# A change to a kernel

A Trainium2 kernel in raw Bass for eight cores. Each change is traced through the code before it is run; then its result is given, and at the end why.

## The inputs

From the reference program:

~~~python
D_MODEL = 1024
BATCH = 8
SEQ = 2048
DEPTH = 2
DEC_BATCH = 128
DEC_SEQ = 8
PAST_LEN = 16384
PAGE_SIZE = 128
N_MIXERS = 2
N_RET_LAYERS = (DEPTH + 1) // 2
N_SWA_LAYERS = DEPTH // 2
RET_HEADS = 4
RET_DK = D_MODEL // RET_HEADS
RET_DV = 2 * D_MODEL // RET_HEADS
RET_CHUNK = 128
ROPE_BASE = 10000.0
SWA_HEADS = 16
SWA_KV_HEADS = 2
SWA_HEAD_DIM = 64
SWA_GROUP = SWA_HEADS // SWA_KV_HEADS
WINDOW = 128
SWA_QKV_WIDTH = (SWA_HEADS + 2 * SWA_KV_HEADS) * SWA_HEAD_DIM
D_FF = -(-8 * D_MODEL // (3 * 256)) * 256
RMS_EPS = 1e-6
GN_EPS = 1e-6
NEG_INF = -1e30
kernel_name = "hybrid_retention_swa_sink_decoder_step"
def setup_inputs(seed: int = 0) -> dict:
    key = jax.random.key(seed)
    ks = jax.random.split(key, 24)
    f32 = jnp.float32
    nr, ns = N_RET_LAYERS, N_SWA_LAYERS
    def w(k, shape, fan_in):
        return jax.random.normal(k, shape, f32) * (fan_in ** -0.5)
    return {
        "x_prompt": jax.random.normal(ks[0], (BATCH, SEQ, D_MODEL), f32),
        "x_sample": jax.random.normal(ks[1], (DEC_BATCH, DEC_SEQ, D_MODEL), f32),
        "state_ret": 0.5 * jax.random.normal(ks[2], (nr, DEC_BATCH, RET_HEADS, RET_DK, RET_DV), f32),
        "cache_swa_k": jax.random.normal(ks[3], (ns, DEC_BATCH, WINDOW, SWA_KV_HEADS, SWA_HEAD_DIM), f32),
        "cache_swa_v": jax.random.normal(ks[4], (ns, DEC_BATCH, WINDOW, SWA_KV_HEADS, SWA_HEAD_DIM), f32),
        "ret_w_q": w(ks[5], (nr, D_MODEL, RET_HEADS * RET_DK), D_MODEL),
        "ret_w_k": w(ks[6], (nr, D_MODEL, RET_HEADS * RET_DK), D_MODEL),
        "ret_w_v": w(ks[7], (nr, D_MODEL, RET_HEADS * RET_DV), D_MODEL),
        "ret_w_g": w(ks[8], (nr, D_MODEL, RET_HEADS * RET_DV), D_MODEL),
        "ret_w_o": w(ks[9], (nr, RET_HEADS * RET_DV, D_MODEL), RET_HEADS * RET_DV),
        "swa_w_qkv": w(ks[10], (ns, D_MODEL, SWA_QKV_WIDTH), D_MODEL),
        "swa_b_qkv": 0.02 * jax.random.normal(ks[11], (ns, SWA_QKV_WIDTH), f32),
        "swa_w_o": w(ks[12], (ns, SWA_HEADS * SWA_HEAD_DIM, D_MODEL), SWA_HEADS * SWA_HEAD_DIM),
        "swa_b_o": 0.02 * jax.random.normal(ks[13], (ns, D_MODEL), f32),
        "swa_sinks": 0.5 * jax.random.normal(ks[14], (ns, SWA_HEADS), f32),
        "norm_mix": 1.0 + 0.02 * jax.random.normal(ks[15], (DEPTH, D_MODEL), f32),
        "norm_ffn": 1.0 + 0.02 * jax.random.normal(ks[16], (DEPTH, D_MODEL), f32),
        "ffn_w1": w(ks[17], (DEPTH, D_MODEL, D_FF), D_MODEL),
        "ffn_w3": w(ks[18], (DEPTH, D_MODEL, D_FF), D_MODEL),
        "ffn_w2": w(ks[19], (DEPTH, D_FF, D_MODEL), D_FF),
        "norm_final": 1.0 + 0.02 * jax.random.normal(ks[20], (D_MODEL,), f32),
    }
~~~

## The kernel

This version passes the check below. Parts that the changes do not touch are left out, as marked.

~~~python
import contextlib
import numpy as np
import concourse.bass as bass
import concourse.mybir as mybir
from concourse.bass_utils import run_bass_kernel_spmd
F32 = mybir.dt.float32
BF16 = mybir.dt.bfloat16
AF = mybir.ActivationFunctionType
ALU = mybir.AluOpType
NCORES = 8
D = 1024
KC = 8
SEQ = 2048
TT = 512
NPT = SEQ // TT
NS = 128
NB = 16
DS = 8
PAST = 16384
DFF = 2816
NF = DFF // 128
RH = 4
EPS = 1e-6
WSLOT = 2048
FH = NF // 2
NEG = -1e30
NWL = 6
NWF = 4
class Buf:
    __slots__ = ("name", "excl", "const", "w", "rs", "tw", "tr")
    def __init__(self, name, excl=False, const=False, pending=None):
        self.name = name
        self.excl = excl
        self.const = const
        self.w = None
        self.rs = dict(pending) if pending else {}
        self.tw = (0.0, "sp")
        self.tr = {}
class Sched:
    ENG = ("pe", "act", "dve", "pool", "sp")
    def __init__(self):
        self.ops = []
        self.cnt = {e: 0 for e in self.ENG}
        self.dcount = {}
        self.sig = set()
        self.cur = []
        self.free = {e: 0.0 for e in self.ENG}
        self.dfree = 0.0
    def op(self, eng, fn, r=(), w=(), dur=0.2, dsem=None):
        self.cur.append((eng, fn, tuple(r), tuple(w), dsem, dur))
    def take(self):
        c = self.cur
        self.cur = []
        return c
    def flush(self):
        self.commit(self.take())
    def commit(self, ops):
        self.sim(ops, True)
        for (eng, fn, r, w, dsem, dur) in ops:
            self.place(eng, fn, r, w, dsem)
# ... lines 61 to 122 left out
    def lat(self, src, eng):
        if src == eng:
            return 0.0 if eng == "pe" else 0.1
        return 0.28 if src == "pe" else 0.2
# ... lines 127 to 130 left out
        def need(key, val):
            if deps.get(key, -1) < val:
                deps[key] = val
# ... lines 134 to 173 left out
    def emit(self, nc, es):
        handles = {"pe": nc.tensor, "act": nc.scalar, "dve": nc.vector, "pool": nc.gpsimd, "sp": nc.sync}
        sems = {e: es.enter_context(nc.semaphore("s_" + e)) for e in self.ENG}
        dsems = {n: es.enter_context(nc.semaphore("d_" + n)) for n in self.dcount}
# ... lines 178 to 201 left out
def _gammas():
    h = np.arange(RH, dtype=np.float64)
    return 1.0 - np.exp2(-(5.0 + h))
# ... lines 205 to 229 left out
def _ref_rope():
    try:
        import jax
        import jax.numpy as jnp
        with jax.default_device(jax.devices("cpu")[0]):
            half = 128
            inv = 1.0 / (10000.0 ** (jnp.arange(half, dtype=jnp.float32) / half))
            pos = jnp.concatenate([jnp.arange(SEQ), PAST + (jnp.arange(NS) % DS)])
            ang = pos.astype(jnp.float32)[:, None] * inv[None, :]
            return np.asarray(jnp.cos(ang), np.float32).T, np.asarray(jnp.sin(ang), np.float32).T
    except Exception:
        f = np.float32
        half = 128
        inv = (f(1.0) / (f(10000.0) ** (np.arange(half, dtype=f) / f(half)))).astype(f)
        pos = np.concatenate([np.arange(SEQ), PAST + (np.arange(NS) % DS)]).astype(f)
        ang = (pos[:, None] * inv[None, :]).astype(f).astype(np.float64)
        return np.cos(ang).astype(f).T, np.sin(ang).astype(f).T
_CONST_CACHE = {}
CF_ID = 0
CF_KD = 128
CF_KDS = 132
CF_MC = 136
CF_MCS = 140
CF_EP = 144
CF_EPS = 148
CF_KZM = 152
CF_N = 156
CB_ID = 0
CB_ONES = 128
CB_CUR = 256
CB_NEW = 384
CB_QZM = 512
CB_MPR = 1024
CB_MSM = 1536
CB_N = 2048
SP_G = 0
SP_BQ = 40
SP_BK = 48
SP_BO = 49
SP_SINK = 57
SP_BKV = 77
SP_N = 77 + 256
def _consts():
    if "c" in _CONST_CACHE:
        return _CONST_CACHE["c"]
    i = np.arange(128)
    _, qdec_p, kdec_p, cd_p = _ref_decay(128)
    _, qdec_s, kdec_s, cd_s = _ref_decay(DS)
    cf = np.zeros((128, CF_N), np.float64)
    cf[:, CF_ID:CF_ID + 128] = np.eye(128)
    for h in range(RH):
        qp = qdec_p[:, h].astype(np.float64)
        qs = qdec_s[i % DS, h].astype(np.float64)
        cf[:, CF_KD + h] = kdec_p[:, h] / 16.0
        cf[:, CF_KDS + h] = kdec_s[i % DS, h] / 16.0
        cf[:, CF_MC + h] = 1.0 / qp / 16.0
        cf[:, CF_MCS + h] = 1.0 / qs / 16.0
        cf[:, CF_EP + h] = EPS / qp / qp
        cf[:, CF_EPS + h] = EPS / qs / qs
    for r in range(4):
        cf[:, CF_KZM + r] = (i % 32) // 8 == r
    ident = np.eye(128)
    ones = np.ones((128, 128))
    cur = (i[:, None] <= i[None, :]).astype(np.float64)
    same = (i[:, None] // DS) == (i[None, :] // DS)
    new = (same & ((i[None, :] % DS) >= (i[:, None] % DS))).astype(np.float64)
    qzm = np.zeros((128, 4, 128))
    for r in range(4):
        qzm[:, r, :] = ((i % 32) // 8 == r)[None, :]
    kk = np.arange(256)[None, :]
    qq = i[:, None]
    ok = np.where(kk < 128, kk > qq, kk - 128 <= qq)
    mpr = np.where(ok, 0.0, NEG)
    msm = np.full((128, 512), NEG)
    ti = (i % DS)[:, None]
    msm[:, 0:128] = np.where(np.arange(128)[None, :] > ti, 0.0, NEG)
    msm[:, 248:248 + DS] = np.where(np.arange(DS)[None, :] <= ti, 0.0, NEG)
    cb = np.concatenate([ident, ones, cur, new, qzm.reshape(128, -1), mpr, mpr, msm], axis=1)
    cosT, sinT = _ref_rope()
    rope = np.stack([cosT, sinT]).astype(np.float32)
    _CONST_CACHE["c"] = (cf.astype(np.float32), cb.astype(np.float32), rope, (cd_p, cd_s))
    return _CONST_CACHE["c"]
def _unit_list():
    u = []
    for h in range(RH):
        u.append((("q", h), "wq", slice(0, D), slice(h * 256, (h + 1) * 256)))
        u.append((("k", h), "wk", slice(0, D), slice(h * 256, (h + 1) * 256)))
        for n_ in ("v", "g"):
            for p_ in range(2):
                u.append(((n_, h, p_), "w" + n_, slice(p_ * 512, (p_ + 1) * 512), slice(h * 512, (h + 1) * 512)))
        for half in range(2):
            u.append((("wo", half, h), "wo", slice(h * 512, (h + 1) * 512), slice(half * 512, (half + 1) * 512)))
    for i in range(4):
        u.append((("q1", i), "wq1", slice(0, D), slice(i * 256, (i + 1) * 256)))
        u.append((("wo1", i), "wo1", slice(0, D), slice(i * 256, (i + 1) * 256)))
    u.append((("kv",), "wkv", slice(0, D), slice(0, 256)))
    for l in range(2):
        for i in range(12):
            f0, nf = _fpair(i)
            for n_ in ("w1", "w3"):
                u.append(((n_, l, i), n_ + str(l), slice(0, D), slice(f0 * 128, (f0 + nf) * 128)))
        for fh in range(2):
            for dm in range(8):
                u.append((("w2", l, fh, dm), "w2" + str(l), slice(fh * FH * 128, (fh + 1) * FH * 128), slice(dm * 128, (dm + 1) * 128)))
    return u
def _fpair(i):
    j = i % 6
    return (i // 6) * FH + 2 * j, 2 if j < 5 else 1
def _dim(s):
    return s.stop - s.start
class Arena:
    def __init__(self, t, cols):
        self.t = t
        self.cols = cols
        self.off = 0
        self.cur = []
        self.pending = {}
    def reset(self):
        for b in self.cur:
            if b.w is not None:
                k, v = b.w
                if self.pending.get(k, -1) < v:
                    self.pending[k] = v
            for k, v in b.rs.items():
                if self.pending.get(k, -1) < v:
                    self.pending[k] = v
        self.cur = []
        self.off = 0
    def buf(self, name):
        b = Buf(name, pending=self.pending)
        self.cur.append(b)
        return b
    def alloc(self, name, shape, dt):
        n = 1
        for s in shape[1:]:
            n *= s
        nb = n * (2 if dt == F32 else 1)
        nb = (nb + 15) // 16 * 16
        assert self.off + nb <= self.cols, (name, self.off, nb, self.cols)
        v = self.t[:, self.off:self.off + nb]
        self.off += nb
        if dt == F32:
            v = v.bitcast(F32)[:, :n]
        else:
            v = v[:, :n]
        if len(shape) == 3:
            v = v.rearrange("p (a b) -> p a b", a=shape[1])
        elif len(shape) == 4:
            v = v.rearrange("p (a b c) -> p a b c", a=shape[1], b=shape[2])
        elif len(shape) == 5:
            v = v.rearrange("p (a b c d) -> p a b c d", a=shape[1], b=shape[2], c=shape[3])
        return v
class Ctx:
    pass
class Pool:
    def __init__(self, ids):
        self.ids = list(ids)
        self.k = 0
        self.held = set()
    def take(self, hold=False):
        for _ in range(len(self.ids)):
            i = self.ids[self.k % len(self.ids)]
            self.k += 1
            if i not in self.held:
                if hold:
                    self.held.add(i)
                return i
        raise RuntimeError("no psum bank")
    def free(self, i):
        self.held.discard(i)
def build_program():
    nc = bass.Bass("TRN2", target_bir_lowering=False)
    def din(name, shape):
        return nc.dram_tensor(name, list(shape), F32, kind="ExternalInput").ap()
    def dout(name, shape):
        return nc.dram_tensor(name, list(shape), F32, kind="ExternalOutput").ap()
# ... lines 406 to 408 left out
    NU = len(ulist)
# ... lines 410 to 427 left out
    wbd = nc.dram_tensor("wbd", [NU, 128, WSLOT], BF16, kind="Internal").ap()
    smpd = nc.dram_tensor("smpd", [RH, 128, 1664], BF16, kind="Internal").ap()
    es = contextlib.ExitStack()
    with es:
        def sb(name, shape, dt):
            return es.enter_context(nc.sbuf_tensor(name, list(shape), dt))
# ... lines 434 to 437 left out
        cb = sb("cbt", [128, CB_N], BF16)
# ... lines 439 to 442 left out
        kT1 = sb("kT1", [128, 128 + TT], BF16)
        v1 = sb("v1", [128, 5, 2, 66], BF16)
# ... lines 445 to 448 left out
        LCOLS, FCOLS, GCOLS = 24832, 7680, 10880
# ... lines 450 to 452 left out
        banks = [es.enter_context(nc.psum_tensor(f"pb{i}", [128, 512], F32)) for i in range(8)]
# ... lines 454 to 459 left out
        def body(planL, planF, totals):
            dry = planL is None
            S = Sched()
# ... lines 463 to 475 left out
            AL, AF_, AG = Arena(arL, LCOLS), Arena(arF, FCOLS), Arena(arG, GCOLS)
            def width(ap):
                n = 1
                for k_ in ap.shape[1:]:
                    n *= k_
                return n
            def mm(out, lhsT, rhs, start, stop, r, w):
                n = width(out)
                d = 0.51 if rhs is ident_f else max(0.062, n * 0.000422)
                S.op("pe", lambda e: e.matmul(out, lhsT, rhs, start=start, stop=stop), r, w, d)
            def pc(n):
                pass
            def tr(out, in_, ident, r, w):
                S.op("pe", lambda e: e.transpose(out, in_, ident), r, w, 0.08)
            def actd(out, bias, scale):
                return 0.186 + width(out) * 0.000833 + (0 if isinstance(bias, float) else 0.093) + (0 if isinstance(scale, float) else 0.093)
            def act(out, in_, func, r, w, bias=0.0, scale=1.0):
                S.op("act", lambda e: e.activation(out=out, in_=in_, func=func, bias=bias, scale=scale), r, w, actd(out, bias, scale))
            def actacc(out, in_, func, r, w, bias, scale, acc):
                S.op("act", lambda e: e.activation(out=out, in_=in_, func=func, bias=bias, scale=scale, accum_out=acc), r, w,
                     0.2 + actd(out, bias, scale))
            def dved(n):
                return 0.155 + n * 0.00104
            def tt(out, in0, in1, op, r, w, eng="dve"):
                S.op(eng, lambda e: e.tensor_tensor(out=out, in0=in0, in1=in1, op=op), r, w, dved(width(out)))
            def stt(out, in0, scalar, in1, op0, op1, r, w):
                S.op("dve", lambda e: e.scalar_tensor_tensor(out=out, in0=in0, scalar=scalar, in1=in1, op0=op0, op1=op1), r, w, dved(width(out)))
            def ts(out, in0, s1, s2, op0, op1, r, w):
                S.op("dve", lambda e: e.tensor_scalar(out=out, in0=in0, scalar1=s1, scalar2=s2, op0=op0, op1=op1), r, w, dved(width(out)))
            def cp(out, in_, r, w):
                S.op("dve", lambda e: e.tensor_copy(out=out, in_=in_), r, w, dved(width(out)))
            def rmax(out, in_, r, w):
                S.op("dve", lambda e: e.tensor_reduce(out=out, in_=in_, axis=mybir.AxisListType.X, op=ALU.max), r, w, dved(width(in_)))
            def recip(out, in_, r, w):
                S.op("dve", lambda e: e.reciprocal(out=out, in_=in_), r, w, 0.165)
            def dma(eng, out, in_, r, w, sem):
                n = 1
                for k_ in in_.shape:
                    n *= k_
                S.op(eng, lambda e: e.dma_start(out=out, in_=in_), r, w, n * 4e-6 / 0.29 * (0.5 if sem[0] in "hb" and sem != "b" else 1.0), dsem=sem)
            def memset(eng, ap, val, w):
                S.op(eng, lambda e: e.memset(ap, val), (), w, dved(width(ap)))
            class Ring:
                def __init__(self, nm, slots, plan):
                    self.nm = nm
                    self.t = slots
                    self.b = [Buf("w" + nm) for _ in slots]
                    self.plan = plan
                    self.k = 0
                    self.rel = 0
                    self.loaded = 0
# ... lines 527 to 562 left out
                def done(self, n=1):
                    self.rel += n
                    self.fill()
            first = {}
            fresh = set()
            RL, RF = Ring("L", wrL, planL), Ring("F", wrF, planF)
# ... lines 569 to 573 left out
            PL, PF = Pool([0, 1, 2, 3]), Pool([4, 5, 6])
            P1 = Pool([0, 1, 2, 3, 4, 5, 6])
            PN = Pool([7])
            P9 = Pool([0, 1, 2, 3, 4, 5, 6, 7])
            PF4 = Pool([4, 5, 6, 7])
            def pb(P, hold=False):
                i = P.take(hold)
                return banks[i], bankb[i], i
# ... lines 582 to 591 left out
            def load_x(t):
                cx = pcx[t % 2]
                for kc in range(KC):
                    dma("sp" if t < 2 else "pool", cx.xT[:, kc, :], xin_p[kc][:, t * TT:(t + 1) * TT], [], [cx.xb[kc]], f"x{t}{kc}")
            def load_rope(t):
                dma("sp", rope[:, :, :], rope_d[:, :, t * TT:(t + 1) * TT].rearrange("c p t -> p c t"), [], [ropeb], "rope")
            def gain(gi, kc):
                return sp[:, SP_G + gi * 8 + kc:SP_G + gi * 8 + kc + 1]
            def rsq(v, y, t, scal, bufs):
                ts(t.bitcast(I32), v.bitcast(I32), 1, None, ALU.logical_shift_right, ALU.bypass, bufs, bufs)
                ts(y.bitcast(I32), t.bitcast(I32), -1, 0x5F376908, ALU.mult, ALU.add, bufs, bufs)
                for c_ in (-2 * 1.50087896, -8 * 1.50000057967):
                    if scal:
                        stt(t, y, v, y, ALU.mult, ALU.mult, bufs, bufs)
                    else:
                        tt(t, y, y, ALU.mult, bufs, bufs)
                        tt(t, t, v, ALU.mult, bufs, bufs)
                    stt(y, t, c_, y, ALU.add, ALU.mult, bufs, bufs)
            ncnt = [0]
            def norm(cx, gi, P, to_x=False, after=None):
                NT = cx.NT
# ... lines 613 to 618 left out
                def sqr(kc):
                    act(cx.hT[:, kc, :NT], cx.xT[:, kc, :NT], AF.Square, [cx.xb[kc]], [cx.hb[kc]])
# ... lines 621 to 652 left out
            def ffn(cxs, l, tanh, P, Ps=None):
                AF_.reset()
                loc = []
                for ci, cx in enumerate(cxs):
                    A = AF_ if ci == 0 else AG
# ... lines 658 to 723 left out
            def gn_gate(ob, obb, g_ap, gbuf, u_ap, ubuf, on_ap, onbuf, epc):
                si = scnt[0] % 6
                scnt[0] += 1
                st = stat[:, si, :]
                B = [statb[si]]
                S.op("dve", lambda e: e.bn_stats(out=st[:, 0:6], in_=ob), [obb], B, 0.7)
                S.op("dve", lambda e: e.bn_aggr(out=st[:, 6:8], in_=st[:, 0:6]), B, B, 0.18)
                v, y, t = st[:, 8:9], st[:, 9:10], st[:, 10:11]
                stt(on_ap, ob, st[:, 6:7], g_ap, ALU.subtract, ALU.mult, [obb, gbuf] + B, [onbuf])
                ts(v, st[:, 7:8], cf[:, epc:epc + 1], 256.0, ALU.add, ALU.mult, B + [cfb], B)
                rsq(v, y, t, True, B)
                act(u_ap, on_ap, AF.Copy, [onbuf] + B, [ubuf], scale=y)
            def layer0(cx, tile_i, P, rider=None, sfin=None, deep=False):
                NT = TT
# ... lines 738 to 770 left out
                def rot(a, b_, bb_, n, cs, sn, rb, dst, dstb):
                    if a == 0:
                        tt(tmp[:, 0, :n], b_[:, :n], cs, ALU.mult, [bb_, rb], [tmpb[0]])
                        tt(tmp[:, 2, :n], b_[:, :n], sn, ALU.mult, [bb_, rb], [tmpb[2]])
                    else:
                        tt(tmp[:, 1, :n], b_[:, :n], sn, ALU.mult, [bb_, rb], [tmpb[1]])
                        tt(tmp[:, 3, :n], b_[:, :n], cs, ALU.mult, [bb_, rb], [tmpb[3]])
                        tt(dst[0], tmp[:, 0, :n], tmp[:, 1, :n], ALU.subtract, [tmpb[0], tmpb[1]], [dstb[0]])
                        tt(dst[1], tmp[:, 2, :n], tmp[:, 3, :n], ALU.add, [tmpb[2], tmpb[3]], [dstb[1]])
                held = {}
                ctr = [0]
                def nstep():
                    ctr[0] += 1
                    return ctr[0]
# ... lines 785 to 810 left out
                def r_qk(hd, which, wu, wub):
                    sg, sgb = stg[hd % 2], stgb[hd % 2]
                    if which == 0:
                        d_, db_ = [sg[:, 0:128], sg[:, 128:256]], [sgb[0], sgb[1]]
                    else:
                        d_, db_ = [kTs[:, 0, :], kTs[:, 1, :]], kTsb
                    for a in range(2):
                        b_, bb_, _ = pb(P)
                        for kc in range(KC):
                            mm(b_[:, :NS], wu[:, kc, a * 128:(a + 1) * 128], rcx.hT[:, kc, :NS], kc == 0, kc == KC - 1, [wub, rcx.hb[kc]], [bb_])
                        rot(a, b_, bb_, NS, rope_s[:, 0, :], rope_s[:, 1, :], ropesb, d_, db_)
# ... lines 822 to 910 left out
                def tail(hd, c):
                    gs = c % 2
                    cs = slice(c * 128, (c + 1) * 128)
                    tb, tbb, _ = pb(P)
                    tbv = tb[:, :].bitcast(BF16)
                    for ec in range(4):
                        tr(tbv[:, ec * 128:(ec + 1) * 128], uu[:, gs, ec * 128:(ec + 1) * 128], ident_bf, [ub[gs], cbb], [tbb])
                    pc(4 * 64)
                    act(uT[:, hd * 4:(hd + 1) * 4, cs], tbv[:, 0:512].rearrange("p (a b) -> p a b", a=4), AF.Copy, [tbb], [uTb[hd][c]])
                wob_ = {}
                if sfin is not None:
                    SF = Ctx()
# ... lines 923 to 985 left out
                    def step(n=1):
                        while pieces and n:
                            try:
                                next(pieces[0])
                                n -= 1
                            except StopIteration:
                                pieces.pop(0)
# ... lines 993 to 1042 left out
            G = Ctx()
            def gstream():
# ... lines 1045 to 1047 left out
                NR = 4
# ... lines 1049 to 1054 left out
                KZ = AG.alloc("KZ", [128, 4, 256], BF16)
# ... lines 1056 to 1058 left out
                NUU = RH * NB * 2
                bk, bb = banks[7], bankb[7]
                def un(n):
                    h, r = divmod(n, NB * 2)
                    return h, r // 2, r % 2
                def load(n):
                    if n < NUU:
                        h, b, a = un(n)
                        dma("pool", S0[n % NR][:, :], st_in[b, h][a * 128:(a + 1) * 128, :], [], [S0b[n % NR]], f"g{n % NR}")
                def cast(n):
                    if n < NUU:
                        act(S0h[n % 2][:, :], S0[n % NR][:, :], AF.Copy, [S0b[n % NR]], [S0hb[n % 2]])
# ... lines 1071 to 1074 left out
                for n in range(NUU):
# ... lines 1076 to 1097 left out
                    if (n + 1) % (NB * 2) == 0:
# ... lines 1099 to 1101 left out
                        yield 0
                        tb, tbb, pi = pb(PF, True)
                        tbv = tb[:, :].bitcast(BF16)
                        for ec in range(4):
                            tr(tbv[:, ec * 128:(ec + 1) * 128], S0h[(n + 1) % 2][:, ec * 128:(ec + 1) * 128], ident_bf, [S0hb[(n + 1) % 2], cbb], [tbb])
                        pc(256)
                        act(uTs[:, h * 4:(h + 1) * 4, :], tbv[:, 0:512].rearrange("p (a b) -> p a b", a=4), AF.Copy, [tbb], [G.uTsb[h]])
                        if h + 1 < RH:
                            dma("sp", gq[:, :], smpd[h + 1], [smpb[h + 1]], [gqb], "gq")
# ... lines 1111 to 1114 left out
                        yield 1
                        PF.free(pi)
            def layer1(cx, tile_i, P, sctx=None):
                NT = TT
                nblk = 4
                AL.reset()
                qT1 = AL.alloc("qT1", [128, 8, NT], BF16)
                qT1b = [[AL.buf("qT1") for _ in range(nblk)] for _ in range(8)]
                oT = qT1
                pn = [AL.alloc("pn", [128, 4, 256], BF16) for _ in range(2)]
                pnb = [[AL.buf("pn") for _ in range(4)] for _ in range(2)]
                pT = [AL.alloc("pT", [128, 1024], BF16) for _ in range(2)]
                pTb = [AL.buf("pT") for _ in range(2)]
                st1 = [AL.alloc("st", [128, 32], F32) for _ in range(3)]
                st1b = [[AL.buf("st") for _ in range(8)] for _ in range(3)]
                osb = [AL.alloc("osb", [128, 1024], BF16) for _ in range(2)]
                osbb = [AL.buf("osb") for _ in range(2)]
                tok = AL.alloc("tok", [128, 2, 256], F32)
                tokb = [AL.buf("tok") for _ in range(2)]
                smp = sctx is not None
                if smp:
                    Kc = AL.alloc("Kc", [128, NB, 128], BF16)
                    Vc = AL.alloc("Vc", [128, NB, 128], BF16)
                    KcT = AL.alloc("KcT", [128, NB, 128], BF16)
                    Kcb, Vcb, KcTb = AL.buf("Kc"), AL.buf("Vc"), [AL.buf("KcT") for _ in range(2)]
                    dma("pool", Kc[:, :, :], ck.rearrange("b k c -> k b c"), [], [Kcb], "kc")
                    dma("pool", Vc[:, :, :], cv.rearrange("b k c -> k b c"), [], [Vcb], "vc")
                    qz = AL.alloc("qz", [128, NB, 2, 8, DS], BF16)
                    qzb = [AL.buf("qz") for _ in range(2)]
                    memset("dve", qz[0:64, :, 1, :, :], 0.0, [qzb[0]])
                    memset("dve", qz[64:128, :, 0, :, :], 0.0, [qzb[1]])
                    oTs = AL.alloc("oTs", [128, 8, NS], BF16)
                    oTsb = [AL.buf("oTs") for _ in range(2)]
                    kTs = AL.alloc("kTs1", [128, NS], BF16)
                    kTsb = AL.buf("kTs1")
                    vs = AL.alloc("vs1", [128, 128], BF16)
                    vsb = AL.buf("vs1")
                    ss = AL.alloc("ss", [128, 4, 256], F32)
                    ssb = AL.buf("ss")
# ... lines 1154 to 1186 left out
                for blk in range(nblk + (1 if smp else 0)):
# ... lines 1188 to 1193 left out
                    for kc in range(KC):
                        mm(bk[:, c0:256], src.hT[:, kc, cs], wu[:, kc, c0:256], kc == 0, kc == KC - 1, [wub, src.hb[kc]], [bb])
                    pc(8 * 70)
                    if last:
                        k_ = 1 if s_ else 0
                        tt(tok[:, k_, :], bk[:, 0:256], sp[:, SP_BKV:SP_BKV + 256], ALU.add, [bb, spb], [tokb[k_]])
                        if s_:
                            cp(vs[:, :], tok[:, 1, 128:256], [tokb[1]], [vsb])
                            for b in range(NB):
                                dma("sp", ks_o[b, 128 - DS:128, :], tok[b * DS:(b + 1) * DS, 1, 0:128], [tokb[1]], [], "ko")
                                dma("sp", vs_o[b, 128 - DS:128, :], tok[b * DS:(b + 1) * DS, 1, 128:256], [tokb[1]], [], "ko")
                        else:
                            dma("sp", kp_o[:, :], tok[:, 0, 0:128], [tokb[0]], [], "ko")
                            dma("sp", vp_o[:, :], tok[:, 0, 128:256], [tokb[0]], [], "ko")
                    if not s_:
                        tt(v1[:, 1 + blk, :, 0:64], bk[:, 128:256].rearrange("p (v d) -> p v d", v=2),
                           sp[:, SP_BKV + 128:SP_BKV + 256].rearrange("p (v d) -> p v d", v=2), ALU.add, [bb, spb], [v1b[1 + blk]])
                    if blk % 2 == 1:
                        yield
                RL.done()
                yield
                def small(st_, stb_, nsv, skv):
                    stt(st_[:, 4:8], st_[:, 0:4], -0.125, nsv, ALU.mult, ALU.min, [stb_[0], nskb], [stb_[1]])
                    tt(st_[:, 8:12], skv, st_[:, 4:8], ALU.add, [spb, stb_[1]], [stb_[2]])
                def q_scores(i):
                    st_, stb_ = st1[i % 3], st1b[i % 3]
                    blk, jp = i // 4, i % 4
                    w_ = 256 if tile_i * nblk + blk > 0 else 128
                    k0 = 256 - w_
                    qs = slice(blk * 128, (blk + 1) * 128)
                    bks = [pb(P) for _ in range(2)]
                    for kvh in range(2):
                        if w_ < 256:
                            for u in range(2):
                                mm(bks[kvh][0][:, u * 256:u * 256 + w_], ident_bf, cb[:, CB_MPR + k0:CB_MPR + 256], u == 0, False, [cbb, cbb2], [bks[kvh][1]])
                        else:
                            mm(bks[kvh][0][:, :], ident_bf, cb[:, CB_MPR:CB_MPR + 512], True, False, [cbb, cbb2], [bks[kvh][1]])
                    for u in range(2):
                        for kvh in range(2):
                            rows = slice(kvh * 64, (kvh + 1) * 64)
                            bk, bb, _ = bks[kvh]
                            mm(bk[:, u * 256:u * 256 + w_], qT1[rows, 2 * jp + u, qs], kT1[rows, blk * 128 + k0:blk * 128 + 256], False, u == 1,
                               [kT1b[blk + 1], kT1b[blk], qT1b[2 * jp + u][blk]], [bb])
                    pc(2 * 220 + 4 * 110)
                    for kvh in range(2):
                        bk, bb, _ = bks[kvh]
                        rmax(st_[:, kvh * 2:kvh * 2 + 2], bk[:, :].rearrange("p (a s) -> p a s", a=2)[:, :, 0:w_], [bb], [stb_[0]])
                    small(st_, stb_, nsk[:, jp * 4:jp * 4 + 4], sp[:, SP_SINK + jp * 4:SP_SINK + jp * 4 + 4])
                    for e in range(4):
                        act(pn[i % 2][:, e, 0:w_], bks[e // 2][0][:, (e % 2) * 256:(e % 2) * 256 + w_], AF.Exp, [bks[e // 2][1], stb_[1]],
                            [pnb[i % 2][e]], bias=st_[:, 4 + e:5 + e], scale=0.125)
                    act(st_[:, 16:20], st_[:, 8:12], AF.Exp, [stb_[2]], [stb_[4]])
                def q_tr(i):
                    blk, jp = i // 4, i % 4
                    nk = 2 if tile_i * nblk + blk > 0 else 1
                    tb, tbb, _ = pb(P)
                    tv = tb[:, :].bitcast(BF16).rearrange("p (k e c) -> p k e c", k=2, e=4)
                    for e in range(4):
                        for k in range(nk):
                            tr(tv[:, k, e, :], pn[i % 2][:, e, k * 128:(k + 1) * 128], ident_bf, [pnb[i % 2][e], cbb], [tbb])
                    pc(4 * nk * 62)
                    act(pT[i % 2][:, 0:nk * 512], tb[:, :].bitcast(BF16)[:, 0:nk * 512], AF.Copy, [tbb], [pTb[i % 2]])
                def q_pv(i):
                    st_, stb_ = st1[i % 3], st1b[i % 3]
                    blk, jp = i // 4, i % 4
                    nk = 2 if tile_i * nblk + blk > 0 else 1
                    ob, obb, _ = pb(P)
                    pv = pT[i % 2][:, :].rearrange("p (k e c) -> p k e c", k=2, e=4)
                    for e in range(4):
                        kvh = e // 2
                        for k in range(nk):
                            vb_ = blk + 2 - nk + k
                            mm(ob[:, e * 65:(e + 1) * 65], pv[:, k, e, :], v1[:, vb_, kvh, 0:65], e == 0 and k == 0, e == 3 and k == nk - 1,
                               [v1b[vb_], pTb[i % 2]], [obb])
                    pc(4 * nk * 62)
                    ov = ob[:, 0:260].rearrange("p (e c) -> p e c", e=4)
                    tt(st_[:, 20:24].unsqueeze(2), ov[:, :, 64:65], st_[:, 16:20].unsqueeze(2), ALU.add, [obb, stb_[4]], [stb_[5]])
                    recip(st_[:, 24:28], st_[:, 20:24], [stb_[5]], [stb_[6]])
                    os_ = osb[blk % 2][:, :].rearrange("p (j v d) -> p v j d", j=8, v=2)[:, :, 2 * jp:2 * jp + 2, :]
                    tt(os_, ob[:, 0:260].rearrange("p (v u c) -> p v u c", v=2, u=2)[:, :, :, 0:64],
                       st_[:, 24:28].rearrange("p (v u) -> p v u", v=2).unsqueeze(3).broadcast_to([128, 2, 2, 64]), ALU.mult,
                       [obb, stb_[6]], [osbb[blk % 2]])
                def q_ot(blk):
                    tb, tbb, _ = pb(P)
                    tv = tb[:, :].bitcast(BF16)
                    for j in range(8):
                        tr(tv[:, j * 128:(j + 1) * 128], osb[blk % 2][:, j * 128:(j + 1) * 128], ident_bf, [osbb[blk % 2], cbb], [tbb])
                    pc(8 * 62)
                    act(oT[:, :, blk * 128:(blk + 1) * 128], tv.rearrange("p (j c) -> p j c", j=8), AF.Copy, [tbb], [qT1b[j][blk] for j in range(8)])
                nq = 4 * nblk
                q_scores(0)
                yield
# ... lines 1286 to 1300 left out
                if smp:
# ... lines 1302 to 1309 left out
                    for i in range(4):
                        st_, stb_ = st1[i % 3], st1b[i % 3]
                        bks = []
                        for half in range(2):
                            bk, bb, _ = pb(P)
                            for u in range(2):
                                stp = 248 - 8 * (i * 4 + half * 2 + u)
                                msk = cb[:, CB_MSM:CB_MSM + 2 * stp].rearrange("p (a s) -> p a s", a=2)[:, :, 0:128]
                                mm(bk[:, u * 256:u * 256 + 256].rearrange("p (a s) -> p a s", a=2), ident_bf, msk, u == 0, False, [cbb, cbb2], [bb])
                            for u in range(2):
                                b = i * 4 + half * 2 + u
                                qv = qz[:, b, :, :, :].rearrange("p a j i -> p (a j i)")
                                mm(bk[:, u * 256:u * 256 + 128], qv, KcT[:, b, :], False, False, [qzb[0], qzb[1], KcTb[b // 8]], [bb])
                                mm(bk[:, u * 256 + 128:u * 256 + 256], qv, kTs[:, :], False, u == 1, [qzb[0], qzb[1], kTsb], [bb])
                            pc(8 * 110)
                            rmax(st_[:, half * 2:half * 2 + 2], bk[:, :].rearrange("p (a s) -> p a s", a=2), [bb], [stb_[0]])
                            bks.append((bk, bb))
                        small(st_, stb_, nsk[:, 16:20], sp[:, SP_SINK + 16:SP_SINK + 20])
                        for e in range(4):
                            actacc(ss[:, e, :], bks[e // 2][0][:, (e % 2) * 256:(e % 2) * 256 + 256], AF.Exp, [bks[e // 2][1], stb_[1]],
                                   [ssb, stb_[3]], st_[:, 4 + e:5 + e], 0.125, st_[:, 12 + e:13 + e])
                        act(st_[:, 16:20], st_[:, 8:12], AF.Exp, [stb_[2]], [stb_[4]])
                        yield
                        tt(st_[:, 20:24], st_[:, 12:16], st_[:, 16:20], ALU.add, [stb_[3], stb_[4]], [stb_[5]])
                        recip(st_[:, 24:28], st_[:, 20:24], [stb_[5]], [stb_[6]])
                        for e in range(4):
                            ts(pn[i % 2][:, e, :], ss[:, e, :], st_[:, 24 + e:25 + e], None, ALU.mult, ALU.bypass, [ssb, stb_[6]], [pnb[i % 2][e]])
                        yield
                        tb, tbb, _ = pb(P)
                        tv = tb[:, :].bitcast(BF16).rearrange("p (k e c) -> p k e c", k=2, e=4)
                        for e in range(4):
                            for k in range(2):
                                tr(tv[:, k, e, :], pn[i % 2][:, e, k * 128:(k + 1) * 128], ident_bf, [pnb[i % 2][e], cbb], [tbb])
                        pc(8 * 62)
                        act(pT[i % 2][:, :], tb[:, :].bitcast(BF16), AF.Copy, [tbb], [pTb[i % 2]])
                        yield
                        ob, obb, _ = pb(P)
                        mm(ob[:, :], vs[:, :], pT[i % 2][:, 512:1024], True, False, [vsb, pTb[i % 2]], [obb])
                        for e in range(4):
                            mm(ob[:, e * 128:(e + 1) * 128], Vc[:, i * 4 + e, :], pT[i % 2][:, e * 128:(e + 1) * 128], False, e == 3, [Vcb, pTb[i % 2]], [obb])
                        pc(700)
                        for kvh in range(2):
                            rows = slice(kvh * 64, (kvh + 1) * 64)
                            cp(oTs[rows, :, i * 32:(i + 1) * 32].rearrange("p j (b i) -> p b j i", i=DS),
                               ob[rows, :].rearrange("p (b a j i) -> p b a j i", b=4, a=2, j=8)[:, :, kvh, :, :], [obb], [oTsb[kvh]])
                        yield
                for u in range(4):
                    wu, wub = RL.get(("wo1", u))
                    for dd in range(2):
                        kc = u * 2 + dd
                        bk, bb, _ = pb(P)
                        for j in range(8):
                            mm(bk[:, :NT], wu[:, j, dd * 128:(dd + 1) * 128], oT[:, j, :], j == 0, j == 7, [wub] + qT1b[j], [bb])
                        pc(8 * 512 * .43)
                        stt(cx.xT[:, kc, :NT], bk[:, :NT], sp[:, SP_BO + kc:SP_BO + kc + 1], cx.xT[:, kc, :NT], ALU.add, ALU.add,
                            [bb, spb, cx.xb[kc]], [cx.xb[kc]])
                        if smp:
                            bk, bb, _ = pb(P)
                            for j in range(8):
                                mm(bk[:, :NS], wu[:, j, dd * 128:(dd + 1) * 128], oTs[:, j, :], j == 0, j == 7, [wub] + oTsb, [bb])
                            pc(8 * 128 * .5)
                            stt(sctx.xT[:, kc, :], bk[:, :NS], sp[:, SP_BO + kc:SP_BO + kc + 1], sctx.xT[:, kc, :], ALU.add, ALU.add,
                                [bb, spb, sctx.xb[kc]], [sctx.xb[kc]])
# ... lines 1373 to 1375 left out
            def sample_ctx():
                c_ = Ctx()
                c_.NT = NS
                c_.xT = AG.alloc("xs", [128, KC, NS], F32)
                c_.hT = AG.alloc("hs", [128, KC, NS], BF16)
                c_.xb = [AG.buf("xs") for _ in range(KC)]
                c_.hb = [AG.buf("hs") for _ in range(KC)]
                dma("sp", c_.xT[:, :, :], xin_s[:, :, :], [], c_.xb, "xs")
                return c_
            SC = Ctx()
            def sfin():
                uTs, uTsb = G.uTs, G.uTsb
                keep_off = AG.off
                AGcur, AG.cur = AG.cur, []
                AG.cur = [b for b in AGcur if b not in uTsb]
                AG.reset()
                AG.cur = list(uTsb)
                AG.off = 16 * NS
                SC.c = sample_ctx()
                return SC.c, uTs, uTsb
            def chain(*gs):
                for g in gs:
                    yield from g
            def fin(t, P):
                cx = pcx[t % 2]
                def after(kc):
                    dma("sp", yout_p[kc][:, t * TT:(t + 1) * TT], cx.xT[:, kc, :], [cx.xb[kc]], [], "yout")
                return norm(cx, 4, P, to_x=True, after=after)
            def ffnp(t, l, tanh, P, s=False):
                return ffn([pcx[t % 2], SC.c] if s else [pcx[t % 2]], l, tanh, P)
            def snorm(gi, P, after=None):
                yield from norm(SC.c, gi, P, to_x=after is not None, after=after)
            def sout(kc):
                dma("sp", yout_s[:, kc, :], SC.c.xT[:, kc, :], [SC.c.xb[kc]], [], "yout")
            def swap(t, P):
                load_x(t)
                yield
                yield from norm(pcx[t % 2], 0, P)
            def nm(t, gi, P):
                return norm(pcx[t % 2], gi, P)
            class Stream:
                def __init__(self, gen, begin, end):
                    self.gen, self.begin, self.end = gen, begin, end
                    self.prog = 0.0
                    self.ops = None
                    self.tok = None
                    self.live = True
                    self.peek()
                def peek(self):
                    try:
                        self.tok = next(self.gen)
                        self.ops = S.take()
                    except StopIteration:
                        self.live = False
                        self.tok = None
                        self.ops = S.take()
            SPREAD = 0.25
# ... lines 1433 to 1436 left out
                def gdone():
                    nun[0] += gen.tok or 0
                    S.commit(gen.ops)
                    gen.peek()
# ... lines 1441 to 1489 left out
            def first_x1():
                load_x(1)
                yield
                yield from norm(pcx[1], 0, PN)
# ... lines 1494 to 1513 left out
        _, rec, res = body(None, None, None)
        _, _, res2 = body(rec["L"], rec["F"], res)
        S, rec3, _ = body(rec["L"], rec["F"], res2)
        S.emit(nc, es)
    return nc
_CACHE = {}
# ... lines 1520 to 1550 left out
    cf32, cb, rope, _ = _consts()
# ... lines 1552 to 1562 left out
def kernel(**inputs):
# ... lines 1564 to 1568 left out
    R = res.results
# ... lines 1570 to 1577 left out
    vs = np.concatenate([R[c]["vs"].reshape(NB, 128, 2, 64) for c in range(NCORES)])[None].astype(f)
    return (y_prompt, y_sample, srp, srs, kp, vp, ks, vs)
~~~

## The check

Each version is built for the chip and then run in the instruction-level simulator with its race detector on. The run must end, and the outputs must be finite and agree with the reference within bounds. A version can fail by a data race, a semaphore race, a deadlock, NaN or inf, wrong values, a read of memory that it has not written, or a refusal by the build. The simulator fills memory that was never written with NaN and refuses most reads of bytes that still belong to an earlier tile.

## Change 1, to the kernel above

~~~diff
--- before.py
+++ after.py
@@ -261,7 +261,9 @@
 CB_QZM = 512
 CB_MPR = 1024
 CB_MSM = 1536
-CB_N = 2048
+CB_SEL = 2048
+CB_PRV = 2176
+CB_N = 2304
 SP_G = 0
 SP_BQ = 40
 SP_BK = 48
@@ -296,15 +298,13 @@
     qzm = np.zeros((128, 4, 128))
     for r in range(4):
         qzm[:, r, :] = ((i % 32) // 8 == r)[None, :]
-    kk = np.arange(256)[None, :]
-    qq = i[:, None]
-    ok = np.where(kk < 128, kk > qq, kk - 128 <= qq)
-    mpr = np.where(ok, 0.0, NEG)
+    mpr = np.tile(np.where(i[None, :] <= i[:, None], 0.0, NEG), (1, 4))
+    sel = (i[None, :] > i[:, None]).astype(np.float64)
     msm = np.full((128, 512), NEG)
     ti = (i % DS)[:, None]
     msm[:, 0:128] = np.where(np.arange(128)[None, :] > ti, 0.0, NEG)
     msm[:, 248:248 + DS] = np.where(np.arange(DS)[None, :] <= ti, 0.0, NEG)
-    cb = np.concatenate([ident, ones, cur, new, qzm.reshape(128, -1), mpr, mpr, msm], axis=1)
+    cb = np.concatenate([ident, ones, cur, new, qzm.reshape(128, -1), mpr, msm, sel, sel.T], axis=1)
     cosT, sinT = _ref_rope()
     rope = np.stack([cosT, sinT]).astype(np.float32)
     _CONST_CACHE["c"] = (cf.astype(np.float32), cb.astype(np.float32), rope, (cd_p, cd_s))
@@ -1124,7 +1124,7 @@
                 pn = [AL.alloc("pn", [128, 4, 256], BF16) for _ in range(2)]
                 pnb = [[AL.buf("pn") for _ in range(4)] for _ in range(2)]
                 pT = [AL.alloc("pT", [128, 1024], BF16) for _ in range(2)]
-                pTb = [AL.buf("pT") for _ in range(2)]
+                pTkb = [[AL.buf("pT") for _ in range(2)] for _ in range(2)]
                 st1 = [AL.alloc("st", [128, 32], F32) for _ in range(3)]
                 st1b = [[AL.buf("st") for _ in range(8)] for _ in range(3)]
                 osb = [AL.alloc("osb", [128, 1024], BF16) for _ in range(2)]
@@ -1215,44 +1215,51 @@
                 def small(st_, stb_, nsv, skv):
                     stt(st_[:, 4:8], st_[:, 0:4], -0.125, nsv, ALU.mult, ALU.min, [stb_[0], nskb], [stb_[1]])
                     tt(st_[:, 8:12], skv, st_[:, 4:8], ALU.add, [spb, stb_[1]], [stb_[2]])
+                def self_sel(out, mask, data, r, w):
+                    S.op("dve", lambda e: e.copy_predicated(out=out, mask=mask, data=data), r, w, dved(width(out)))
                 def q_scores(i):
                     st_, stb_ = st1[i % 3], st1b[i % 3]
                     blk, jp = i // 4, i % 4
-                    w_ = 256 if tile_i * nblk + blk > 0 else 128
+                    two = tile_i * nblk + blk > 0
+                    qs = slice(blk * 128, (blk + 1) * 128)
+                    w_ = 256 if two else 128
                     k0 = 256 - w_
-                    qs = slice(blk * 128, (blk + 1) * 128)
                     bks = [pb(P) for _ in range(2)]
-                    for kvh in range(2):
-                        if w_ < 256:
-                            for u in range(2):
-                                mm(bks[kvh][0][:, u * 256:u * 256 + w_], ident_bf, cb[:, CB_MPR + k0:CB_MPR + 256], u == 0, False, [cbb, cbb2], [bks[kvh][1]])
-                        else:
-                            mm(bks[kvh][0][:, :], ident_bf, cb[:, CB_MPR:CB_MPR + 512], True, False, [cbb, cbb2], [bks[kvh][1]])
+                    if not two:
+                        for kvh in range(2):
+                            bv = bks[kvh][0][:, :].rearrange("p (u s) -> p u s", u=2)[:, :, 128:256]
+                            mm(bv, ident_bf, cb[:, CB_MPR:CB_MPR + 256].rearrange("p (u s) -> p u s", u=2), True, False, [cbb, cbb2], [bks[kvh][1]])
                     for u in range(2):
                         for kvh in range(2):
                             rows = slice(kvh * 64, (kvh + 1) * 64)
                             bk, bb, _ = bks[kvh]
-                            mm(bk[:, u * 256:u * 256 + w_], qT1[rows, 2 * jp + u, qs], kT1[rows, blk * 128 + k0:blk * 128 + 256], False, u == 1,
+                            mm(bk[:, u * 256 + k0:u * 256 + 256], qT1[rows, 2 * jp + u, qs], kT1[rows, blk * 128 + k0:blk * 128 + 256], two and u == 0, u == 1,
                                [kT1b[blk + 1], kT1b[blk], qT1b[2 * jp + u][blk]], [bb])
-                    pc(2 * 220 + 4 * 110)
                     for kvh in range(2):
                         bk, bb, _ = bks[kvh]
-                        rmax(st_[:, kvh * 2:kvh * 2 + 2], bk[:, :].rearrange("p (a s) -> p a s", a=2)[:, :, 0:w_], [bb], [stb_[0]])
+                        cv_ = bk[:, :].rearrange("p (u s) -> p u s", u=2)
+                        if two:
+                            sel = cb[:, CB_SEL:CB_SEL + 128].bitcast(mybir.dt.uint16).unsqueeze(1).broadcast_to([128, 2, 128])
+                            self_sel(cv_[:, :, 128:256], sel, cv_[:, :, 0:128], [cbb2, bb], [bb])
+                        rmax(st_[:, kvh * 2:kvh * 2 + 2], cv_[:, :, 128:256], [bb], [stb_[0]])
                     small(st_, stb_, nsk[:, jp * 4:jp * 4 + 4], sp[:, SP_SINK + jp * 4:SP_SINK + jp * 4 + 4])
                     for e in range(4):
-                        act(pn[i % 2][:, e, 0:w_], bks[e // 2][0][:, (e % 2) * 256:(e % 2) * 256 + w_], AF.Exp, [bks[e // 2][1], stb_[1]],
+                        o_ = (e % 2) * 256 + 128
+                        act(pn[i % 2][:, e, 0:128], bks[e // 2][0][:, o_:o_ + 128], AF.Exp, [bks[e // 2][1], stb_[1]],
                             [pnb[i % 2][e]], bias=st_[:, 4 + e:5 + e], scale=0.125)
                     act(st_[:, 16:20], st_[:, 8:12], AF.Exp, [stb_[2]], [stb_[4]])
                 def q_tr(i):
                     blk, jp = i // 4, i % 4
-                    nk = 2 if tile_i * nblk + blk > 0 else 1
                     tb, tbb, _ = pb(P)
-                    tv = tb[:, :].bitcast(BF16).rearrange("p (k e c) -> p k e c", k=2, e=4)
+                    tv = tb[:, 0:256].bitcast(BF16).rearrange("p (e c) -> p e c", e=4)
                     for e in range(4):
-                        for k in range(nk):
-                            tr(tv[:, k, e, :], pn[i % 2][:, e, k * 128:(k + 1) * 128], ident_bf, [pnb[i % 2][e], cbb], [tbb])
-                    pc(4 * nk * 62)
-                    act(pT[i % 2][:, 0:nk * 512], tb[:, :].bitcast(BF16)[:, 0:nk * 512], AF.Copy, [tbb], [pTb[i % 2]])
+                        tr(tv[:, e, :], pn[i % 2][:, e, 0:128], ident_bf, [pnb[i % 2][e], cbb], [tbb])
+                    pv = pT[i % 2][:, :].rearrange("p (k e c) -> p k e c", k=2, e=4)
+                    for k in range(2):
+                        if k == 0 and tile_i * nblk + blk == 0:
+                            continue
+                        m0 = (CB_PRV, CB_CUR)[k]
+                        tt(pv[:, k, :, :], tv, cb[:, m0:m0 + 128].unsqueeze(1).broadcast_to([128, 4, 128]), ALU.mult, [tbb, cbb2], [pTkb[i % 2][k]])
                 def q_pv(i):
                     st_, stb_ = st1[i % 3], st1b[i % 3]
                     blk, jp = i // 4, i % 4
@@ -1263,8 +1270,8 @@
                         kvh = e // 2
                         for k in range(nk):
                             vb_ = blk + 2 - nk + k
-                            mm(ob[:, e * 65:(e + 1) * 65], pv[:, k, e, :], v1[:, vb_, kvh, 0:65], e == 0 and k == 0, e == 3 and k == nk - 1,
-                               [v1b[vb_], pTb[i % 2]], [obb])
+                            mm(ob[:, e * 65:(e + 1) * 65], pv[:, k + 2 - nk, e, :], v1[:, vb_, kvh, 0:65], e == 0 and k == 0, e == 3 and k == nk - 1,
+                               [v1b[vb_], pTkb[i % 2][k + 2 - nk]], [obb])
                     pc(4 * nk * 62)
                     ov = ob[:, 0:260].rearrange("p (e c) -> p e c", e=4)
                     tt(st_[:, 20:24].unsqueeze(2), ov[:, :, 64:65], st_[:, 16:20].unsqueeze(2), ALU.add, [obb, stb_[4]], [stb_[5]])
@@ -1341,12 +1348,12 @@
                             for k in range(2):
                                 tr(tv[:, k, e, :], pn[i % 2][:, e, k * 128:(k + 1) * 128], ident_bf, [pnb[i % 2][e], cbb], [tbb])
                         pc(8 * 62)
-                        act(pT[i % 2][:, :], tb[:, :].bitcast(BF16), AF.Copy, [tbb], [pTb[i % 2]])
+                        act(pT[i % 2][:, :], tb[:, :].bitcast(BF16), AF.Copy, [tbb], pTkb[i % 2])
                         yield
                         ob, obb, _ = pb(P)
-                        mm(ob[:, :], vs[:, :], pT[i % 2][:, 512:1024], True, False, [vsb, pTb[i % 2]], [obb])
+                        mm(ob[:, :], vs[:, :], pT[i % 2][:, 512:1024], True, False, [vsb] + pTkb[i % 2], [obb])
                         for e in range(4):
-                            mm(ob[:, e * 128:(e + 1) * 128], Vc[:, i * 4 + e, :], pT[i % 2][:, e * 128:(e + 1) * 128], False, e == 3, [Vcb, pTb[i % 2]], [obb])
+                            mm(ob[:, e * 128:(e + 1) * 128], Vc[:, i * 4 + e, :], pT[i % 2][:, e * 128:(e + 1) * 128], False, e == 3, [Vcb] + pTkb[i % 2], [obb])
                         pc(700)
                         for kvh in range(2):
                             rows = slice(kvh * 64, (kvh + 1) * 64)
~~~

### Trace

1. The diff, hunk by hunk.
 - Constants: CB_SEL=2048, CB_PRV=2176, CB_N 2048 to 2304.
 - `_consts`: `mpr` becomes one 128x128 causal bias tiled four times; `sel` is added and the concatenation order changes.
 - layer1 buffers: `pTb` (2 Bufs) becomes `pTkb` (2x2 Bufs).
 - `q_scores`: new `self_sel`; bias matmul only in block 0; start flags change; select, max and Exp work on 128 merged columns.
 - `q_tr`: four transposes, then DVE multiplies instead of an ACT copy.
 - `q_pv`: the half of `pT` is indexed `k + 2 - nk`.
 - Sample path: `pTkb[i % 2]` replaces `[pTb[i % 2]]`.

2. Column offsets. ident 0, ones 128, cur 256, new 384, qzm 512 (width 512), mpr 1024 (4*128=512), msm 1536 (512), sel 2048, sel.T 2176, end 2304. These equal every CB constant, and msm keeps its place for the sample masks.

3. Is the merge mathematically the same attention? The old mask kept a previous key c when c > q and a current key c when c <= q. For each column c exactly one of the two is kept, so 128 columns hold every valid score. q=0: current column 0, previous 1..127. q=64: current 0..64, previous 65..127. q=127: current 0..127, no previous. `sel[q,c] = c > q` puts previous scores exactly where the current ones are invalid. The merge drops nothing.

4. PSUM bits for `two`. Per bank kvh: the u=0 matmul has start=`two and u == 0`=True and writes columns 0..255; it clears the whole 2 KiB bank's bits. The u=1 matmul has start False and writes columns 256..511, whose bits are clear, so it overwrites. By the Trainium skill's PSUM page, a write without `first_mm` overwrites where the bit is clear; this is its one-start-per-bank idiom. Row groups 0..63 and 64..127 write different banks, `bks[0]` and `bks[1]`, so no two row tiles meet in one bank within one `q_scores` call. This holds even with the full-array bias matmul gone.

5. Block 0 of tile 0: `two` False, w_=128, k0=128. The bias writes [2,128] at columns 128..255 and 384..511 with start True. The q·k matmuls write `u*256+128 : u*256+256`, start False: bits set, so they add. The rhs is `kT1[rows, 128:256]`, the current block. The bias is 0 for c<=q, else -1e30. Columns 0..127 and 256..383 stay stale; is any read? `rmax` takes `cv_[:, :, 128:256]`, Exp takes offset 128 or 384, and the select is under `if two`. Nothing stale is read.

6. Operands of the new instruction. `copy_predicated` out: PSUM fp32 [128,2,128], step 256 on u. Data: PSUM fp32, same shape, columns 0..127 and 256..383, disjoint from out. Mask: SBUF, bf16 viewed as uint16; 1.0 is 0x3F80, nonzero, and 0.0 is 0. It is broadcast over u with step 0. The Trainium skill allows one PSUM tensor input to a VectorE instruction: data is that one, as mask is in SBUF. Output elements are 4 bytes, legal for PSUM. All start at partition 0. If the instruction also read its old output, that would be a second PSUM access; the skill does not say that it does, and a predicated copy only has to withhold writes. The builder's dtype rule for a 2-byte mask with 4-byte data is not printed and stays a residual risk.

7. Ordering around it. It reads `[cbb2, bb]` and writes `[bb]`. The PE writer of `bb` precedes it; `rmax` reads `bb` after it on the same engine. A same-engine read after a write is not safe on VectorE without a wait or an explicit drain. `lat` returns 0.1 for the same non-PE engine, which points to tracked same-engine dependencies, though `place` is partly left out. The dependency is declared just as `rsq` declares its chain in `B`. Exp on ACT reads `bks[..][1]`, declared after the DVE write. No undeclared access is found.

8. `q_tr`. `tb[:, 0:256].bitcast(BF16)` gives 512 elements, viewed [4,128]: 4*128=512. Each transpose writes an aligned even run of bf16. It reads `pn[:, e, 0:128]`, all written by Exp. `tv` is [c, q]. k=1 multiplies by CUR, 1 where c<=q; k=0 by PRV = sel.T, 1 where c>q. Both match step 3. The multiply has one PSUM input, bf16, and an SBUF mask; output is SBUF bf16 [128,4,128]. PSUM bf16 reads are legal.

9. `q_pv`. i=0, nk=1: k=0 reads `pv[:, 1]`, buffer `pTkb[..][1]`, v1 block 1. Half 0 was skipped and is not read. i=4 (blk 1), nk=2: k=0 reads half 0 with v1 block 1, k=1 reads half 1 with block 2. i=15 (blk 3): blocks 3 and 4. In a later tile blk 0 uses v1 blocks 0 and 1, as before. Column 64 of v1 supplies the denominator: the masked halves sum to all 128 probabilities, and `st_[16:20]` adds the sink.

10. Slot reuse of `pT`: item i+2 writes `pTkb[i%2][k]`, read by item i's matmuls under the same Bufs, so write-after-read is declared. In the sample path ACT writes the whole `pT` and declares both Bufs; both groups of matmuls read both. `pn` there is fully written, 256 wide, before the transposes. No printed `pTb` of layer1 remains.

11. Who writes the new constant columns? The DMA and cast that fill `cb` are left out. Host and device shapes are printed with `CB_N` at `sb("cbt", [128, CB_N], BF16)`. Whether `cbb2` covers 256 and 2048..2303 is unseen. `mpr` and `msm` at 1024..2047 already go with `cbb2`, so the tail following it is likely.

12. Does `CB_CUR` under `cbb2` open a race? Its load split is left out; the printed lines show no later writer, and layer1 runs after layer0.

13. Space: 256*2=512 bytes more per partition. The total cannot be formed, as several allocations are left out.

14. NaN: Exp's input is merged score minus a max over the same columns, or -1e30 in block 0, giving 0. The diagonal key always survives, so the denominator is positive. Prior precision is kept: scores stay fp32, probabilities bf16.

15. Weighing. No printed fault was found. The riskiest new access is the in-bank `copy_predicated` from PSUM to PSUM; `self_sel(cv_[:, :, 128:256], sel, cv_[:, :, 0:128], [cbb2, bb], [bb])` closes its ordering, and the integer view of the mask and fp32 output close legality as far as stated. Remaining doubt is a builder refusal on that operand mix or on space, then an unseen fixed-width load of `cb`. The forecast is that the check will be passed.

Verdict before the run: it passes the check (chance of passing: 79 in 100).

### Result

The version passed the check. It also gave the right result on a Trainium2 chip.

## Why change 1 passed

A near version failed with a data race:

~~~text
PsumBankConflict: PSUM bank conflict (core 0): PE WRITE(pb1) and the earlier PE WRITE(pb1) both use PSUM bank 1, partitions 0-31, and nothing orders them: the earlier instruction is PE instruction #2564 and engine PE is only synchronized with PE instructions through #2538. PSUM collision: two Tensor Engine matmuls from different row tiles (stationary operands at SBUF partitions 0 and 64, tiling mode 64x128) write the same PSUM bank quadrant (partitions 0-127 and 0-127) without ordering. The PE array runs different row tiles of one tiling mode concurrently; on trn2 this is NRT error 1004 (PSUM_COLLISION) at 4 or more fp32 columns per matmul and silently wrong sums at 1-2 columns.
[cut]
~~~

From that version to this one (the hunks that bear on the fault; one other is left out):

~~~diff
--- before.py
+++ after.py
@@ -1221,27 +1223,28 @@
                     two = tile_i * nblk + blk > 0
                     qs = slice(blk * 128, (blk + 1) * 128)
-                    bc, bcb, _ = pb(P)
-                    sides = [(bc, bcb, 128)]
-                    if two:
-                        bp, bpb, _ = pb(P)
-                        sides = [(bp, bpb, 0)] + sides
-                    else:
-                        mm(bc[:, :], ident_bf, cb[:, CB_MPR:CB_MPR + 512], True, False, [cbb, cbb2], [bcb])
-                    for bk, bb, k0 in sides:
-                        for u in range(2):
-                            for kvh in range(2):
-                                rows = slice(kvh * 64, (kvh + 1) * 64)
-                                e = kvh * 2 + u
-                                mm(bk[:, e * 128:(e + 1) * 128], qT1[rows, 2 * jp + u, qs], kT1[rows, blk * 128 + k0:blk * 128 + k0 + 128],
-                                   two and e == 0, e == 3, [kT1b[blk + k0 // 128], qT1b[2 * jp + u][blk]], [bb])
-                    cv_ = bc[:, :].rearrange("p (e s) -> p e s", e=4)
-                    if two:
-                        sel = cb[:, CB_SEL:CB_SEL + 128].bitcast(mybir.dt.uint16).unsqueeze(1).broadcast_to([128, 4, 128])
-                        pv_ = bp[:, :].rearrange("p (e s) -> p e s", e=4)
-                        S.op("dve", lambda e: e.copy_predicated(out=cv_, mask=sel, data=pv_), [bpb, cbb2, bcb], [bcb], dved(512))
-                    rmax(st_[:, 0:4], cv_, [bcb], [stb_[0]])
+                    w_ = 256 if two else 128
+                    k0 = 256 - w_
+                    bks = [pb(P) for _ in range(2)]
+                    if not two:
+                        for kvh in range(2):
+                            bv = bks[kvh][0][:, :].rearrange("p (u s) -> p u s", u=2)[:, :, 128:256]
+                            mm(bv, ident_bf, cb[:, CB_MPR:CB_MPR + 256].rearrange("p (u s) -> p u s", u=2), True, False, [cbb, cbb2], [bks[kvh][1]])
+                    for u in range(2):
+                        for kvh in range(2):
+                            rows = slice(kvh * 64, (kvh + 1) * 64)
+                            bk, bb, _ = bks[kvh]
+                            mm(bk[:, u * 256 + k0:u * 256 + 256], qT1[rows, 2 * jp + u, qs], kT1[rows, blk * 128 + k0:blk * 128 + 256], two and u == 0, u == 1,
+                               [kT1b[blk + 1], kT1b[blk], qT1b[2 * jp + u][blk]], [bb])
+                    for kvh in range(2):
+                        bk, bb, _ = bks[kvh]
+                        cv_ = bk[:, :].rearrange("p (u s) -> p u s", u=2)
+                        if two:
+                            sel = cb[:, CB_SEL:CB_SEL + 128].bitcast(mybir.dt.uint16).unsqueeze(1).broadcast_to([128, 2, 128])
+                            self_sel(cv_[:, :, 128:256], sel, cv_[:, :, 0:128], [cbb2, bb], [bb])
+                        rmax(st_[:, kvh * 2:kvh * 2 + 2], cv_[:, :, 128:256], [bb], [stb_[0]])
                     small(st_, stb_, nsk[:, jp * 4:jp * 4 + 4], sp[:, SP_SINK + jp * 4:SP_SINK + jp * 4 + 4])
                     for e in range(4):
-                        act(pn[i % 2][:, e, 0:128], bc[:, e * 128:(e + 1) * 128], AF.Exp, [bcb, stb_[1]],
+                        o_ = (e % 2) * 256 + 128
+                        act(pn[i % 2][:, e, 0:128], bks[e // 2][0][:, o_:o_ + 128], AF.Exp, [bks[e // 2][1], stb_[1]],
                             [pnb[i % 2][e]], bias=st_[:, 4 + e:5 + e], scale=0.125)
                     act(st_[:, 16:20], st_[:, 8:12], AF.Exp, [stb_[2]], [stb_[4]])
~~~

The easiest place to break is the score matmuls of `q_scores`. `rows = slice(kvh * 64, (kvh + 1) * 64)` puts the stationary operand at partitions 0 or 64, so kvh 0 and kvh 1 are different row tiles, which the PE may run concurrently. The Trainium skill's PSUM page says that two such writes into one bank and quadrant collide, and that software must order them.

Here `bks = [pb(P) for _ in range(2)]` and `bk, bb, _ = bks[kvh]` give each row tile its own bank. The two u matmuls of one bank share a row tile. Only u == 0 has start when `two` holds; u == 1 then overwrites clear bits in its own columns.

The near version looped over `sides` and sent all four pairs to `bk[:, e * 128:(e + 1) * 128]` of one bank, alternating kvh. Its message reports two PE writes to pb1 with stationary operands at partitions 0 and 64. They are likely adjacent kvh 0 and kvh 1 score matmuls; the message does not name the lines. Disjoint columns did not help, because the rule goes by bank and quadrant.

With one bank per kvh, this version has the select work inside one bank, `cv_[:, :, 0:128]` into `cv_[:, :, 128:256]`, on disjoint columns and with `bb` declared.

The trace in hindsight. The forecast was right. Step 4 decided it: "Row groups 0..63 and 64..127 write different banks, `bks[0]` and `bks[1]`".

Step 11 is false in "Host and device shapes are printed with `CB_N`": only the device line `sb("cbt", [128, CB_N], BF16)` prints it. The host width comes from the concatenation, 4*128 + 3*512 + 2*128 = 2304.

Steps 7, 11, 12 and 13 rested partly on left-out lines: same-engine waits, the `cb` load, its order against layer1, and the space total. The pass settles the builder's acceptance of the 2-byte mask with fp32 data, the space and the filled `cb` tail; the correct chip run supports the select in silicon.

To carry over. When score matmuls of one tiling mode whose stationary operands start at different partitions, such as 0 and 64, are repacked into PSUM, check that no two row tiles write the same bank and quadrant, or that their writes to it are ordered; disjoint columns of one bank and quadrant are not enough.
